# A change to a kernel

A Trainium2 kernel in Tile. Each change is traced through the code before it is run; then its result is given, and at the end why.

## The inputs

From the reference program:

~~~python
D_MODEL = 1024
BATCH = 1
SEQ = 1024
DEPTH = 2
N_META = 16
D_MIX = 1024
FOURIER_HEADS = 4
FOURIER_HEAD_DIM = 64
D_FOURIER = FOURIER_HEADS * FOURIER_HEAD_DIM
POOL_WINDOWS = (2, 4, 8, 16)
N_POOL_GROUPS = 4
POOL_GROUP_DIM = 64
D_POOL = N_POOL_GROUPS * POOL_GROUP_DIM
MLA_HEADS = 4
QK_NOPE_DIM = 128
QK_ROPE_DIM = 64
V_HEAD_DIM = 128
D_ATTN = MLA_HEADS * V_HEAD_DIM
Q_LORA_RANK = 384
KV_LORA_RANK = 256
ROPE_THETA = 10000.0
QUERY_BLOCK = 128
NORM_EPS = 1e-6
IN_SIZES = (D_FOURIER, D_FOURIER, D_POOL, D_POOL, Q_LORA_RANK, KV_LORA_RANK, QK_ROPE_DIM, D_ATTN)
D_IN = 2 * D_FOURIER + 2 * D_POOL + Q_LORA_RANK + KV_LORA_RANK + QK_ROPE_DIM + D_ATTN
kernel_name = "hymba_fnet_pool_mla_encoder"
_drawn_inputs = setup_inputs
def setup_inputs(seed: int = 0) -> dict:
    key = jax.random.key(seed)
    ks = jax.random.split(key, 13)
    f32 = jnp.float32
    nrm = lambda k, shape, fan: jax.random.normal(k, shape, f32) * (fan ** -0.5)
    return {
        "x": jax.random.normal(ks[0], (BATCH, SEQ, D_MODEL), f32),
        "meta_tokens": jax.random.normal(ks[1], (N_META, D_MODEL), f32),
        "norm_w": 1.0 + 0.02 * jax.random.normal(ks[2], (DEPTH, D_MODEL), f32),
        "w_in": nrm(ks[3], (DEPTH, D_MODEL, D_IN), D_MODEL),
        "fourier_w": nrm(ks[4], (DEPTH, FOURIER_HEADS, FOURIER_HEAD_DIM, FOURIER_HEAD_DIM), FOURIER_HEAD_DIM),
        "pool_w": nrm(ks[5], (DEPTH, N_POOL_GROUPS, POOL_GROUP_DIM, POOL_GROUP_DIM), POOL_GROUP_DIM),
        "pool_scale": 1.0 + 0.02 * jax.random.normal(ks[6], (DEPTH, D_POOL), f32),
        "q_norm_w": 1.0 + 0.02 * jax.random.normal(ks[7], (DEPTH, Q_LORA_RANK), f32),
        "w_uq": nrm(ks[8], (DEPTH, Q_LORA_RANK, MLA_HEADS * (QK_NOPE_DIM + QK_ROPE_DIM)), Q_LORA_RANK),
        "kv_norm_w": 1.0 + 0.02 * jax.random.normal(ks[9], (DEPTH, KV_LORA_RANK), f32),
        "w_ukv": nrm(ks[10], (DEPTH, KV_LORA_RANK, MLA_HEADS * (QK_NOPE_DIM + V_HEAD_DIM)), KV_LORA_RANK),
        "w_out": nrm(ks[11], (DEPTH, D_MIX, D_MODEL), D_MIX),
        "final_norm_w": 1.0 + 0.02 * jax.random.normal(ks[12], (D_MODEL,), f32),
    }
def setup_inputs(seed=0):
    import zlib
    import numpy as np
    out = dict(_drawn_inputs(seed))
    spreads = {}
    factors = {'norm_w': 4.224,
     'pool_scale': 7.785,
     'q_norm_w': 8.0,
     'kv_norm_w': 8.0,
     'final_norm_w': 2.888}
    for name, (base, spread) in spreads.items():
        noise = np.random.default_rng([zlib.crc32(name.encode()), seed]).standard_normal(out[name].shape)
        drawn = base * np.exp(spread * noise) if base else spread * noise
        out[name] = __import__('jax').numpy.asarray(drawn.astype(out[name].dtype))
    for name, factor in factors.items():
        out[name] = (out[name] * factor).astype(out[name].dtype)
    return out
~~~

## The kernel

This version passes the check below. Parts that the changes do not touch are left out, as marked.

~~~python
import math
from contextlib import ExitStack
import concourse.bass as bass
import concourse.tile as tile
from concourse import mybir
from concourse.masks import make_identity
from concourse._compat import with_exitstack
F32 = mybir.dt.float32
F32R = mybir.dt.float32r
AF = mybir.ActivationFunctionType
ALU = mybir.AluOpType
AX = mybir.AxisListType
P = 128
L = 1040
META = 16
DEPTH = 2
D = 1024
KC = D // P
HEADS = 4
EPS = 1e-6
SCALE = 192.0 ** -0.5
NF = 262
COL = dict(f=0, fg=256, p=512, pg=768, cq=1024, ckv=1408, kr=1664, ag=1728)
FULL = [(0, 348), (348, 348), (696, 344)]
REAL = [(0, 512), (512, 512)]
V_NORM, V_PS, V_Q, V_KV, V_FIN = 0, 16, 20, 26, 30
NVEC = 38
def fp(ap):
    return ap.bitcast(F32)
@with_exitstack
def hymba_encoder(ctx: ExitStack, tc: tile.TileContext, ht, win, wkr, vecs, fw, pw, wuq, wuk, wuv,
                  wout, cos_t, sin_t, dft_t, feat_t, fix_t, out):
    nc = tc.nc
    ctr = [0]
    def nm(s):
        ctr[0] += 1
        return f"{s}_{ctr[0]}"
    const = ctx.enter_context(tc.tile_pool(name="const", bufs=1))
    sl_pool = ctx.enter_context(tc.tile_pool(name="slabs", bufs=NSLAB))
    w_pool = ctx.enter_context(tc.tile_pool(name="weights", bufs=7))
    k2_pool = ctx.enter_context(tc.tile_pool(name="mid", bufs=NMID))
    sm_pool = ctx.enter_context(tc.tile_pool(name="small", bufs=4))
    psum = ctx.enter_context(tc.tile_pool(name="psum", bufs=6, space=bass.MemoryType.PSUM))
    dram = ctx.enter_context(tc.tile_pool(name="scratch", bufs=1, space=bass.MemoryType.DRAM))
    def slab(name, dt=F32, shape=(P, 1056)):
        return sl_pool.tile(list(shape), dt, tag="slab", name=nm(name))
    def mid(name, shape, dt=F32R):
        return k2_pool.tile(list(shape), dt, tag="mid", name=nm(name))
    def small(name, shape, bufs=4):
        return sm_pool.tile(list(shape), F32, tag=name, name=nm(name), bufs=bufs)
    def bank(tag="mm"):
        return psum.tile([P, 512], F32, tag=tag, name=nm(tag), bufs=NMM if tag == "mm" else 8 - NMM)
    def mm(o, a, b, first, last):
        nc.tensor.matmul(o, a, b, start=first, stop=last)
    def mm3(o, wh, wl, xh, xl, first, last):
        mm(o, wh, xh, first, False)
        mm(o, wh, xl, False, False)
        mm(o, wl, xh, False, last)
    def hilo(hi, lo, src):
        nc.scalar.copy(hi, src)
        nc.vector.tensor_tensor(lo, src, fp(hi), ALU.subtract)
    wide = const.tile([P, 512], F32R, name="ones")
    nc.vector.memset(fp(wide), 1.0)
    ones = wide[:, 0:P]
    warm = bank("t")
    for _ in range(NWARM):
        mm(warm, ones, wide, True, True)
    del warm
    ident = const.tile([P, P], F32, name="ident")
    make_identity(nc, ident)
    vec = const.tile([P, NVEC], F32, name="vec")
    fix = const.tile([P, 2, 16], F32, name="fix")
    turn = const.tile([P, 2], F32, name="turn")
    iv = ident[:, 0:96].rearrange("p (a t c) -> p t a c", a=3, t=2)
    def col(base, i):
        return vec[:, base + i:base + i + 1]
    jobs = []
    for l in range(DEPTH):
        for name in ("ckv", "kr", "p", "pg", "f", "fg", "ag", "cq"):
            if name == "kr":
                for hf in range(2):
                    jobs.append(("kr", wkr[l, :, 4 * hf:4 * hf + 4, :], 4, 64))
                continue
            halves = [(t, hf) for t in range({"ag": 4, "cq": 3}.get(name, 2)) for hf in range(2)]
            if l == 0 and name == "ckv":
                halves = [(0, 0), (1, 0), (0, 1), (1, 1)]
            for t, hf in halves:
# ... lines 88 to 100 left out
    raw, split = {}, {}
    pos = [0, 0, 0]
    def w_load(upto):
        while pos[0] < min(upto, len(jobs)):
            kind, src, k, m = jobs[pos[0]]
            t = w_pool.tile([P, k, m], F32, tag="raw", name=nm("wraw"), bufs=3)
            nc.sync.dma_start(t, src)
            raw[pos[0]] = t
            pos[0] += 1
    def w_split(upto):
        while pos[1] < min(upto, len(jobs)):
            i = pos[1]
            kind, src, k, m = jobs[i]
            r = raw.pop(i)
            if kind == "kr":
                t = w_pool.tile([P, k, 2 * m], F32R, tag="whl", name=nm("whl"))
                hilo(t[:, :, 0:m], t[:, :, m:2 * m], r)
                split[i] = (t, None)
            elif kind == "pair":
                t = slab("wp", F32R, (P, 2, k, m))
                hilo(t[:, 0], t[:, 1], r)
                split[i] = (t[:, 0], t[:, 1])
            else:
                hi = w_pool.tile([P, k, m], F32R, tag="whl", name=nm("whi"))
                lo = w_pool.tile([P, k, m], F32R, tag="whl", name=nm("wlo"))
                hilo(hi, lo, r)
                split[i] = (hi, lo)
            pos[1] += 1
    def w_get():
        i = pos[2]
        ahead = i + 1
        while ahead < min(i + 3, len(jobs)) and jobs[ahead][0] != "pair":
            ahead += 1
        w_load(ahead)
        w_split(ahead)
        w_load(ahead + 2)
        pos[2] += 1
        return split.pop(i)
    def inv_rms(ssq, n, count, eps_row=None, alloc=None, mul=1.0, more=()):
        alloc = alloc or slab
        v, y, t = alloc("v"), alloc("y"), alloc("nt")
        if n > 512:
            sh, sl = alloc("sh", F32R), alloc("sl", F32R)
            hilo(sh[:, :n], sl[:, :n], ssq[:, :n])
        for c0, m in (FULL if n == L else REAL if n == L - META else [(0, n)]):
            b = bank("t")
            if n > 512:
                mm(b[:, :m], ones, sh[:, c0:c0 + m], True, False)
                mm(b[:, :m], ones, sl[:, c0:c0 + m], False, True)
            else:
                parts = [ssq] + list(more)
                for i, q in enumerate(parts):
                    mm(b[:, :m], fp(ones), q[:, c0:c0 + m], i == 0, i == len(parts) - 1)
            if eps_row is None:
                nc.vector.tensor_scalar(v[:, c0:c0 + m], b[:, :m], 1.0 / count, EPS, ALU.mult, ALU.add)
            else:
                nc.vector.scalar_tensor_tensor(v[:, c0:c0 + m], b[:, :m], 1.0 / count, eps_row[:, c0:c0 + m],
                                               ALU.mult, ALU.add)
        nc.scalar.activation(y[:, :n], v[:, :n], AF.Abs_reciprocal_sqrt)
        nc.scalar.activation(t[:, :n], y[:, :n], AF.Square)
        nc.vector.scalar_tensor_tensor(t[:, :n], t[:, :n], -0.5 * mul, v[:, :n], ALU.mult, ALU.mult)
        nc.vector.scalar_tensor_tensor(y[:, :n], t[:, :n], 1.5 * mul, y[:, :n], ALU.add, ALU.mult)
        return v, y
    def add_square(acc, x, n):
        q = slab("sq")
        nc.scalar.activation(q[:, :n], x[:, :n], AF.Square)
        if acc is None:
            return q
        nc.vector.tensor_tensor(acc[:, :n], acc[:, :n], q[:, :n], ALU.add)
        return acc
    def norm_in(l, k, hh, hl, h):
        w = col(V_NORM, 8 * l + k)
        nc.scalar.activation(hh, h, AF.Copy, scale=w)
        nc.vector.scalar_tensor_tensor(hl, h, w, fp(hh), ALU.mult, ALU.subtract)
    h1_d = dram.tile([KC, P, L], F32, name="h1_d")
    part_d = [dram.tile([KC, P, L], F32, name=f"part_d{l}") for l in range(DEPTH)]
    gate_d = [dram.tile([HEADS, P, L], F32, name=f"gate_d{l}") for l in range(DEPTH)]
# ... lines 178 to 180 left out
    for i in range(2):
        kind, src, k, m = jobs[i]
        first.append((src, w_pool.tile([P, k, m], F32, tag="raw", name=nm("wraw"), bufs=3),
                      w_pool.tile([P, k, m], F32R, tag="whl", name=nm("whi")),
                      w_pool.tile([P, k, m], F32R, tag="whl", name=nm("wlo"))))
    def first_load(i, ks):
        src, r, hi, lo = first[i]
        nc.sync.dma_start(r[:, ks], src[:, ks])
    def first_split(i, ks):
        src, r, hi, lo = first[i]
        hilo(hi[:, ks], lo[:, ks], r[:, ks])
    for k in range(KC):
        h = slab("h")
        if k == 0:
            first_load(0, slice(0, 1))
        for c0, n in (FULL if k == 0 else [(0, L)]):
            nc.sync.dma_start(h[:, c0:c0 + n], ht[k, :, c0:c0 + n])
            if k == 0 and c0 == 0:
                first_load(1, slice(0, 1))
        if k == 1:
            first_load(0, slice(1, 4))
            first_load(1, slice(1, 4))
            pos[0] = 2
        hs.append(h)
        if k == 3:
            w_load(3)
    for k in range(KC):
        hh, hl = slab("hh", F32R), slab("hl", F32R)
        if k == 0:
            first_split(0, slice(0, 1))
        for c0, n in (FULL if k == 0 else [(0, L)]):
            norm_in(0, k, hh[:, c0:c0 + n], hl[:, c0:c0 + n], hs[k][:, c0:c0 + n])
            if k == 0 and c0 == 0:
                first_split(1, slice(0, 1))
        HH.append((hh, hl))
        if k == 0:
            for src, r, hi, lo in first:
                nc.gpsimd.tensor_copy(hi[:, 1, 0:1], fp(hh[:, 1000:1001]))
            first_split(0, slice(1, 4))
            first_split(1, slice(1, 4))
            for i in range(2):
                split[i] = first[i][2:]
            pos[1] = 2
            del first
    for h in hs:
        ssq = add_square(ssq, h, L)
    hs = []
    nc.sync.dma_start(fix, fix_t)
    for l in range(DEPTH):
        off = 0 if l == 0 else META
        NQ = L - off
        CQ = FULL if l == 0 else REAL
        h_src = ht if l == 0 else h1_d
        def in_tile(chunks, o0, evac):
            bs = [bank() for _ in chunks]
            for hf in range(2):
                hi, lo = w_get()
                for (c0, n), b in zip(chunks, bs):
                    for kk in range(4):
# ... lines 240 to 245 left out
            for (c0, n), b in zip(chunks, bs):
                evac(b[:, :n], c0, n)
        def run(gen):
            for _ in gen:
                pass
        def raw_tile(chunks, o0):
            z = slab("z")
            return z, in_tile(chunks, o0, lambda b, c0, n: nc.scalar.copy(z[:, c0:c0 + n], b))
        def scaled_tile(chunks, o0, shift=0, fn=None):
            z = slab("u")
            def evac(b, c0, n):
                o = z[:, shift + c0:shift + c0 + n]
                nc.vector.tensor_tensor(o, b, R[:, o0 + c0:o0 + c0 + n], ALU.mult)
                if fn is not None:
                    nc.scalar.activation(o, o, fn)
            return z, in_tile(chunks, o0, evac)
        def tile_now(pair):
            run(pair[1])
            return pair[0]
        zk = []
        if l == 0:
            zk = [slab("z"), slab("z")]
            bs = [[bank() for _ in FULL] for _ in range(2)]
            for hf in range(2):
                ws = [w_get(), w_get()]
# ... lines 271 to 276 left out
            for z, bt in zip(zk, bs):
                for (c0, n), b in zip(FULL, bt):
                    nc.scalar.copy(z[:, c0:c0 + n], b[:, :n])
            del ws, bs
            vh, R = inv_rms(ssq, L, D)
        else:
            zk.append(tile_now(raw_tile(FULL, 0)))
            vh, R = inv_rms(ssq, L, D)
            zk.append(tile_now(raw_tile(FULL, 0)))
        er = slab("er")
        nc.vector.tensor_scalar(er[:, :L], vh[:, :L], EPS, None, ALU.mult)
        s = add_square(add_square(None, zk[0], L), zk[1], L)
        del vh, ssq
        kz = slab("kz")
        ktmp = slab("ktmp")
        bs = [bank() for _ in FULL]
        for hf in range(2):
            t, _ = w_get()
            for ci, (c0, n) in enumerate(FULL):
                for kk in range(4):
                    k = 4 * hf + kk
                    b = bs[ci]
                    if k == 0:
                        mm(b[:, :n], t[:, kk, :], HH[k][0][:, c0:c0 + n], True, False)
                    mm(b[0:64, :n], t[:, kk, 0:64], HH[k][1][:, c0:c0 + n], False, False)
                    if k > 0:
                        mm(b[:, :n], t[:, kk, :], HH[k][0][:, c0:c0 + n], False, k == KC - 1)
        for (c0, n), b in zip(FULL, bs):
# ... lines 305 to 315 left out
        def normed(z, s, n, count, wbase, er_ap, mul=1.0):
            _, rr = inv_rms(s, n, count, er_ap, mul=mul)
            for i, zz in enumerate(z):
                nc.vector.scalar_tensor_tensor(zz[:, :n], zz[:, :n], col(wbase, i), rr[:, :n], ALU.mult, ALU.mult)
        def parts_of(z, n):
            res = []
            for zz in z:
                hi, lo = slab("ch", F32R), slab("cl", F32R)
                hilo(hi[:, :n], lo[:, :n], zz[:, :n])
                res.append((hi, lo))
            return res
# ... lines 327 to 372 left out
        MIX = [None] * 4
        def split_mix(i, m):
            hi, lo = slab("mh", F32R), slab("ml", F32R)
            hilo(hi[:, :NQ], lo[:, :NQ], m[:, :NQ])
            MIX[i] = (hi, lo)
        def pool_mix(j):
            m = slab("pm")
            hi, lo = yp[j]
            for c0, n in CQ:
                b = bank()
                mm3(b[:, :n], pwh[:, j, :], pwl[:, j, :], hi[:, off + c0:off + c0 + n], lo[:, off + c0:off + c0 + n],
                    True, True)
                nc.vector.scalar_tensor_tensor(m[:, c0:c0 + n], b[:, :n], col(V_PS, 2 * l + j), PG[j][:, c0:c0 + n],
                                               ALU.mult, ALU.mult)
            split_mix(2 + j, m)
            yp[j] = PG[j] = None
        FH = []
# ... lines 390 to 403 left out
        PG.append(tile_now(scaled_tile(CQ, off, fn=AF.Silu)))
        yp.append(windows(0))
        PG.append(tile_now(scaled_tile(CQ, off, fn=AF.Silu)))
# ... lines 407 to 411 left out
        FG = [tile_now(scaled_tile(CQ, off, fn=AF.Silu))]
# ... lines 413 to 423 left out
        for part in range(2):
# ... lines 425 to 429 left out
        FG.append(tile_now(scaled_tile(CQ, off, fn=AF.Silu)))
        Y = [slab("y0"), slab("y1")]
# ... lines 432 to 524 left out
        for t in range(3):
# ... lines 526 to 528 left out
            if t == 0:
                CK = parts_of(zk, L)
                del zk
            if t == 1:
                KRH, KRL = slab("krh", F32R), slab("krl", F32R)
                hilo(KRH[:, :L], KRL[:, :L], ka[:, :L])
                del ka
        del HH, z
        def nope(src, kc, chunks, name):
            hi, lo = slab(name + "h", F32R), slab(name + "l", F32R)
            wh, wl = w_get()
            for c0, n in chunks:
                b = bank()
                for k in range(kc):
                    mm3(b[:, :n], wh[:, k, :], wl[:, k, :], src[k][0][:, c0:c0 + n], src[k][1][:, c0:c0 + n],
                        k == 0, k == kc - 1)
                hilo(hi[:, c0:c0 + n], lo[:, c0:c0 + n], b[:, :n])
            return hi, lo
        KN = [nope(CK, 2, FULL, "kn") for _ in range(HEADS)]
        for o in range(KC):
# ... lines 549 to 559 left out
            if o == 0:
                normed(zq, s, NQ, 384, V_Q + 3 * l, er[:, off:off + NQ], SCALE)
                del s, er
            if o == 3:
                CQN = parts_of(zq, NQ)
                del zq
        del MIX
        cs, sn = slab("cos"), slab("sin")
        nc.sync.dma_start(cs[:, :NQ], cos_t[:, off:off + NQ])
# ... lines 569 to 571 left out
        w1, w2 = w_get(), w_get()
        for c0, n in CQ:
            r = slice(c0, c0 + n)
            b1, b2 = bank(), bank()
            for b, (wh, wl) in ((b1, w1), (b2, w2)):
                for k in range(3):
                    mm3(b[:, :n], wh[:, k, :], wl[:, k, :], CQN[k][0][:, r], CQN[k][1][:, r], k == 0, k == 2)
            nc.vector.tensor_tensor(q1[:, r], b1[:, :n], cs[:, r], ALU.mult)
            nc.vector.tensor_tensor(tb[:, r], b1[:, :n], sn[:, r], ALU.mult)
            nc.vector.tensor_tensor(ta[:, r], b2[:, :n], sn[:, r], ALU.mult)
            nc.vector.tensor_tensor(q2[:, r], b2[:, :n], cs[:, r], ALU.mult)
        nc.vector.tensor_tensor(q1[:, :NQ], q1[:, :NQ], ta[:, :NQ], ALU.subtract)
        nc.vector.tensor_tensor(q2[:, :NQ], q2[:, :NQ], tb[:, :NQ], ALU.add)
        del ta, tb, cs, sn
        parts = []
        for q in (q1, q2):
            hi, lo = slab("qrh", F32R), slab("qrl", F32R)
            hilo(hi[:, :NQ], lo[:, :NQ], q[:, :NQ])
            parts += [hi, lo]
        del q1, q2, q, hi, lo
        QR = []
        for h in range(HEADS):
            t = slab("qr", F32R)
            for i, src in enumerate(parts):
                nc.sync.dma_start(fp(t[32 * i:32 * i + 32, :NQ]), fp(src[32 * h:32 * h + 32, :NQ]))
            QR.append(t)
        del parts, src, t
        crh = const.tile([P, 2, 96], F32R, name=nm("crh"), tag="crh")
        crl = const.tile([P, 2, 96], F32R, name=nm("crl"), tag="crl")
        for i, t in enumerate((crh, crl)):
            for k in range(2):
                for r in range(0, 96, 16):
                    nc.vector.tensor_copy(t[:, k, r:r + 16], fp(CK[k][i][:, 1024:1040]))
        wv = [w_get() for _ in range(2)]
        VV = []
        vr = [const.tile([96, 512], F32R, name=nm("vr"), tag=f"vr{t}") for t in range(2)]
# ... lines 608 to 610 left out
        for c in range(9):
            b = bank()
            m = 96 if c == 8 else P
            for k in range(2):
# ... lines 615 to 619 left out
            if c == 8:
                for t in range(2):
                    nc.scalar.activation(vr[t], b[0:96, :], AF.Copy, scale=turn[0:96, t:t + 1])
                    nc.vector.scalar_tensor_tensor(vr[t][64:96, :], b[64:96, :], turn[64:96, t:t + 1],
                                                   fp(vr[t][64:96, :]), ALU.mult, ALU.subtract)
            else:
                v = slab("v", F32R, (P, 2, 512))
                hilo(v[:, 0, :], v[:, 1, :], b)
                VV.append(v)
        del CK, wv
        QN = [nope(CQN, 3, CQ, "qn") for _ in range(2)]
        groups = [(h, g, [256 * g, 256 * g + P]) for h in range(HEADS) for g in range(4)]
        def scores(h, c):
            qs = slice(c, c + P)
            (qh, ql), (kh, kl) = QN[h], KN[h]
            mx = small("mx", [P, 4])
            bs = []
            for i, (c0, n) in enumerate(FULL):
                ks = slice(c0, c0 + n)
                o = bank()[:, :n]
                mm(o, qh[:, qs], kh[:, ks], True, False)
                mm(o, qh[:, qs], kl[:, ks], False, False)
                mm(o, ql[:, qs], kh[:, ks], False, False)
                mm(o, QR[h][:, qs], KRH[:, ks], False, False)
                mm(o, QR[h][:, qs], KRL[:, ks], False, True)
                nc.vector.tensor_reduce(mx[:, i:i + 1], o, AX.X, ALU.max)
                bs.append(o)
            nc.vector.tensor_reduce(mx[:, 3:4], mx[:, 0:3], AX.X, ALU.max, negate=True)
            return P, mx, bs
        def rest_parts():
            q3, qr3 = mid("q3", [P, 4, P]), mid("qr3", [P, 64])
            nc.gpsimd.memset(fp(q3), 0.0)
            for h in range(HEADS):
                r = slice(16 * h, 16 * h + 16)
                nc.gpsimd.tensor_copy(q3[:, h, 16 * h:16 * h + 16], fp(QN[h][0][:, 1024:1040]))
                nc.gpsimd.tensor_copy(q3[:, h, 64 + 16 * h:80 + 16 * h], fp(QN[h][1][:, 1024:1040]))
                nc.gpsimd.tensor_copy(qr3[:, r], fp(QR[h][:, 1024:1040]))
            return q3, qr3
        def scores_rest(parts):
            q3, qr3 = parts
            mx = small("mx", [P, 4])
            s3, bs = slab("s3"), []
            for i, (c0, n) in enumerate(FULL):
                ks = slice(c0, c0 + n)
                b = bank()
                o, s = b[0:64, :n], s3[0:64, ks]
                for h in range(HEADS):
                    if h == 0:
                        mm(b[:, :n], q3[:, h, :], KN[h][0][:, ks], True, False)
                    mm(o, q3[:, h, 0:64], KN[h][1][:, ks], False, False)
                mm(o, qr3, KRH[:, ks], False, False)
                mm(o, qr3, KRL[:, ks], False, False)
                for h in range(1, HEADS):
                    mm(b[:, :n], q3[:, h, :], KN[h][0][:, ks], False, h == HEADS - 1)
                nc.scalar.copy(s, b[64:128, :n])
                nc.vector.tensor_tensor(s, o, s, ALU.add)
                nc.vector.tensor_reduce(mx[0:64, i:i + 1], s, AX.X, ALU.max)
                bs.append(s)
            nc.vector.tensor_reduce(mx[0:64, 3:4], mx[0:64, 0:3], AX.X, ALU.max, negate=True)
            return 64, mx, bs, s3
        def transposes_rest(p):
            t3 = sm_pool.tile([P, 2, 8, 64], F32R, tag="t3", name=nm("t3"), bufs=1)
            r3 = sm_pool.tile([16, 2, 64], F32R, tag="r3", name=nm("r3"), bufs=1)
            b = bank("t")
            bv = b.rearrange("p (a c) -> p a c", a=8)
            for kc in range(8):
                nc.tensor.transpose(bv[:, kc, :], p[0:64, kc * P:(kc + 1) * P], ident[0:64, 0:64])
            hilo(t3[:, 0], t3[:, 1], bv)
            b = bank("t")
            nc.tensor.transpose(b[0:16, 0:64], p[0:64, 1024:1040], ident[0:64, 0:64])
            hilo(r3[:, 0, :], r3[:, 1, :], b[0:16, 0:64])
            return t3, r3
        def soft(sc, rem=None):
            m, mx, bs, *own = sc
            p = own[0] if own else slab("p")
            sums = small("sums", [P, 4])
            for i, (c0, n) in enumerate(FULL):
                nc.scalar.activation(p[0:m, c0:c0 + n], bs[i], AF.Exp, bias=mx[0:m, 3:4],
                                     accum_out=sums[0:m, i:i + 1])
            nc.vector.tensor_reduce(sums[0:m, 3:4], sums[0:m, 0:3], AX.X, ALU.add)
            nc.vector.reciprocal(sums[0:m, 3:4], sums[0:m, 3:4])
            if rem is None:
                nc.vector.tensor_scalar(p[0:m, :L], p[0:m, :L], sums[0:m, 3:4], None, ALU.mult)
            else:
                nc.scalar.activation(rem, p[:, 1024:1040], AF.Copy, scale=sums[:, 3:4])
                nc.vector.tensor_scalar(p[:, :1024], p[:, :1024], sums[:, 3:4], None, ALU.mult)
            return p
        def transposes(grp, which):
            h, g, rem, ps, pt = grp
            extra = l == 0 and g == 3
            hr = slice(16 * h, 16 * h + 16)
            for kp in which:
                b = bank("t")
                if kp == 4:
                    nc.tensor.transpose(b[0:32, 0:P], rem, ident)
                    pr = sm_pool.tile([96, P], F32R, tag="pr", name=nm("pr"), bufs=2)
                    nc.scalar.copy(pr[0:32, :], b[0:32, 0:P])
                    nc.scalar.copy(pr[64:96, :], fp(pr[0:32, :]))
                    nc.vector.tensor_tensor(pr[32:64, :], b[0:32, 0:P], fp(pr[0:32, :]), ALU.subtract)
                    pt[4] = [pr]
                    if extra:
                        pe_ = sm_pool.tile([96, 16], F32R, tag="pe", name=nm("pe"), bufs=1)
                        nc.gpsimd.memset(fp(pe_), 0.0)
                        for r, i in ((0, 0), (32, 1), (64, 0)):
                            nc.gpsimd.tensor_copy(pe_[r:r + 16, :], fp(rest[1][:, i, hr]))
                        pt[4].append(pe_)
                    continue
                hi, lo = mid("pth", [P, 2, 272]), mid("ptl", [P, 2, 272])
                bv = b.rearrange("p (a c) -> p a c", a=2)
                for a in range(2):
                    kc = 2 * kp + a
                    for t in range(2):
                        nc.tensor.transpose(bv[:, a, t * P:(t + 1) * P], ps[t][:, kc * P:(kc + 1) * P], ident)
                hilo(hi[:, :, 0:256], lo[:, :, 0:256], bv)
                if extra:
                    for i, t in enumerate((hi, lo)):
                        nc.gpsimd.tensor_copy(t[:, :, 256:272], fp(rest[0][:, i, 2 * kp:2 * kp + 2, hr]))
                pt[kp] = (hi, lo)
        gate, mixa, WP = {}, {}, []
        def values(grp):
            h, g, _, _, pt = grp
            c = 256 * g
            n = min(256 if l or g < 3 else 272, NQ - c)
            if h not in mixa:
                mixa[h] = (slab("mah", F32R), slab("mal", F32R))
            b = bank()
            vs = slice(h * P, h * P + P)
            for kc in range(8):
                ph, pl = pt[kc // 2][0][:, kc % 2, 0:n], pt[kc // 2][1][:, kc % 2, 0:n]
                mm(b[:, :n], VV[kc][:, 0, vs], ph, kc == 0, False)
                mm(b[:, :n], VV[kc][:, 0, vs], pl, False, False)
                mm(b[:, :n], VV[kc][:, 1, vs], ph, False, False)
            mm(b[:, 0:P], vr[0][:, vs], pt[4][0], False, False)
            if n > 256:
                mm(b[:, 256:n], vr[0][:, vs], pt[4][1], False, False)
            mm(b[:, P:256], vr[1][:, vs], pt[4][0], False, True)
            m = small("om", [P, 272], 2)
            nc.vector.tensor_tensor(m[:, :n], b[:, :n], gate[h][:, c:c + n], ALU.mult)
            hi, lo = mixa[h]
            hilo(hi[:, c:c + n], lo[:, c:c + n], m[:, :n])
        CO = [(0, 256), (256, 256), (512, 264), (776, 264)] if l == 0 else [(256 * i, 256) for i in range(4)]
        last = l + 1 == DEPTH
        HN, ssn, sq_end = [], None, []
        def out_mm(ci, o):
            c0, n = CO[ci]
            b = bank()
            for k in range(4):
                mm3(b[:, :n], WP[o][0][:, k, :], WP[o][1][:, k, :], mixa[k][0][:, c0:c0 + n],
                    mixa[k][1][:, c0:c0 + n], k == 0, k == 3)
            return b
        def out_load(ci, q):
            c0, n = CO[ci]
            t = slab("hq", shape=(P, 4, 264))
            nc.sync.dma_start(t[:, :, :n], part_d[l][4 * q:4 * q + 4, :, c0:c0 + n].rearrange("o p n -> p o n"))
            return t
        def out_evac(ci, o, b, t):
            c0, n = CO[ci]
            cs_ = slice(c0, c0 + n)
            h = t[:, o % 4, :n]
            nc.vector.tensor_tensor(h, h, b[:, :n], ALU.add)
            if not last:
                norm_in(l + 1, o, HN[o][0][:, cs_], HN[o][1][:, cs_], h)
            if o == 0:
                nc.scalar.activation(ssn[:, cs_], h, AF.Square)
            else:
                q = mid("sq", [P, 272], F32)
                nc.scalar.activation(q[:, :n], h, AF.Square)
                if last and ci == 3 and o >= 6:
                    sq_end.append(q)
                    return
                eng = nc.vector if last and ci == 3 else nc.gpsimd
                eng.tensor_tensor(ssn[:, cs_], ssn[:, cs_], q[:, :n], ALU.add)
            if last and ci < 3:
                nc.scalar.activation(h, h, AF.Copy, scale=col(V_FIN, o))
            if not last and o % 4 == 3:
                nc.sync.dma_start(h1_d[o - 3:o + 1, :, cs_].rearrange("o p n -> p o n"), t[:, :, :n])
        def final_rms(ci):
            c0, n = CO[ci]
            return inv_rms(ssn[:, c0:c0 + n], n, D, more=sq_end, alloc=lambda s_, dt=F32: mid(s_, [P, 272], dt))[1]
        def final_out(ci, ts, r):
            c0, n = CO[ci]
            for o in range(KC):
                h = ts[o // 4][:, o % 4, :n]
                eng = nc.gpsimd if ci == 2 or o in (1, 3, 5) else nc.vector
                eng.tensor_tensor(h, h, r[:, :n], ALU.mult)
                if o % 2 == 1:
                    nc.sync.dma_start(out[o - 1:o + 1, :, c0:c0 + n].rearrange("o p n -> p o n"),
                                      ts[o // 4][:, o % 4 - 1:o % 4 + 1, :n])
        prev, pend, rest = None, None, None
        for gi, (h, g, tiles) in enumerate(groups):
            if g == 0:
                gate[h] = slab("gate")
                nc.sync.dma_start(gate[h][:, :NQ], gate_d[l][h, :, :NQ])
            cur = (h, g, small("rm", [P, 32], 3), [], [None] * 5)
            sc = scores(h, tiles[0])
            if gi == 0:
                cur[3].append(soft(sc, cur[2][:, 0:16]))
                QN.append(nope(CQN, 3, CQ, "qn"))
            if pend is not None:
                values(pend)
                if pend[1] == 3:
                    gate.pop(pend[0])
            if gi > 0:
                cur[3].append(soft(sc, cur[2][:, 0:16]))
            if prev is not None:
                transposes(prev, (0, 1))
            sc = scores(h, tiles[1])
            if gi == 0:
                QN.append(nope(CQN, 3, CQ, "qn"))
                del CQN
                if l == 0:
                    rest = rest_parts()
            if prev is not None:
                transposes(prev, (2, 3, 4))
                prev[3].clear()
            cur[3].append(soft(sc, cur[2][:, 16:32]))
            if l == 0 and gi == 2:
                rest = soft(scores_rest(rest))
            if l == 0 and gi == 3:
                rest = transposes_rest(rest)
            if g == 3:
                QN[h] = KN[h] = QR[h] = None
            if gi >= 12:
                WP += [w_get(), w_get()]
            pend, prev = prev, cur
        del QN, KN, QR, KRH, KRL
        values(pend)
        tq = out_load(0, 0)
        early = [out_mm(0, o) for o in range(3)]
        transposes(prev, (0, 1, 2, 3, 4))
        prev[3].clear()
        early.append(out_mm(0, 3))
        values(prev)
        del VV, prev, cur, pend, rest
        gate.clear()
        if not last:
            HN += [(slab("hh", F32R), slab("hl", F32R)) for _ in range(KC)]
        ssn = slab("ssq")
        fin, r = None, None
        for ci in range(4):
            ts = []
            for o in range(KC):
                if o % 4 == 0:
                    t = tq if tq is not None else out_load(ci, o // 4)
                    tq = None
                    ts.append(t)
                b = early.pop(0) if early else out_mm(ci, o)
                out_evac(ci, o, b, t)
                if o == 1 and fin is not None:
                    r = final_rms(ci - 1)
            if last:
                if fin is not None:
                    final_out(ci - 1, fin, r)
                fin = ts
            del t, ts
        if last:
            for o in range(KC):
                h = fin[o // 4][:, o % 4, :CO[3][1]]
                nc.scalar.activation(h, h, AF.Copy, scale=col(V_FIN, o))
            final_out(3, fin, final_rms(3))
        else:
            HH, ssq = HN, ssn
        del mixa, WP, HN, ssn, fin, r
NSLAB = 36
NMID = 10
NMM = 6
NWARM = 9
TILE_OF = dict(f=0, fg=2, p=4, pg=6, cq=8, ckv=11, ag=13)
def _tables():
    import numpy as np
    def parts(x):
        hi = x.astype(np.float32)
        def r12(v):
            m, e = np.frexp(v)
            return np.ldexp(np.rint(m * 4096.0) / 4096.0, e)
        hi = r12(x)
        lo = r12(x - hi)
        return hi.astype(np.float32), lo.astype(np.float32)
    inv = np.float32(1.0) / (10000.0 ** (np.arange(0, 64, 2) / 64)).astype(np.float32)
    ang = (np.arange(L, dtype=np.float32)[:, None] * inv[None, :]).astype(np.float64)
    cos_t = np.tile(np.cos(ang).astype(np.float32).T, (4, 1))
    sin_t = np.tile(np.sin(ang).astype(np.float32).T, (4, 1))
    n = np.arange(261)
    dft = np.zeros((4, 261, 2, NF), np.float32)
    half = np.where((n == 0) | (n == 260), 0.5, 1.0)[:, None]
    for ty in range(4):
        odd = ty % 2
        k = 2 * np.arange(260 if odd else 261) + odd
        th = 2.0 * np.pi * ((n[:, None] * k[None, :]) % L) / L
        t = (np.cos(th) if ty < 2 else np.sin(th)) * half
        t[np.abs(t) < 1e-12] = 0.0
        dft[ty, :, 0, :len(k)], dft[ty, :, 1, :len(k)] = parts(t)
    main = np.zeros((4, 3, P, 2, NF), np.float32)
    main[:, 0:2] = dft[:, 0:256].reshape(4, 2, P, 2, NF)
    for ty in range(4):
        e = 5 * (ty % 2)
        for r, i in ((0, 0), (32, 0), (64, 1)):
            main[ty, 2, r + e:r + e + 5, 0] = dft[ty, 256:261, i]
    dft = main
    c = np.arange(64)
    th = 2.0 * np.pi * ((c[:, None] * c[None, :]) % 64) / 64
    feat = np.zeros((P, 2, P), np.float32)
    nrm = 1.0 / math.sqrt(L * 64)
    for b in range(2):
        feat[64 * b:64 * b + 64, 0, 64 * b:64 * b + 64] = np.cos(th) * nrm
        feat[64 * b:64 * b + 64, 1, 64 * b:64 * b + 64] = np.sin(th) * nrm
    fix = np.ones((P, 2, 16), np.float32)
    for g, w in enumerate((2, 4, 8, 16)):
        r = slice(64 * (g % 2), 64 * (g % 2) + 64)
        for s in range(16):
            i = s if s < 8 else L - 16 + s
            cnt = min(i + w // 2, L) - max(i - w // 2, 0)
            fix[r, g // 2, s] = w / cnt
    return dict(cos_t=cos_t, sin_t=sin_t, dft_t=dft, feat_t=feat, fix_t=fix)
def layout(x, meta_tokens, norm_w, w_in, fourier_w, pool_w, pool_scale, q_norm_w, w_uq, kv_norm_w, w_ukv,
# ... lines 935 to 941 left out
    for name, c0 in starts.items():
        for t in range(cnt.get(name, 2)):
            win[:, TILE_OF[name] + t] = w4[..., c0 + P * t:c0 + P * t + P].transpose(0, 2, 1, 3)
    wkr = w4[..., 1664:1728].transpose(0, 2, 1, 3)
    def cols(v):
        return v.reshape(-1, P).T
    vecs = np.concatenate([cols(norm_w), cols(pool_scale), cols(q_norm_w), cols(kv_norm_w), cols(final_norm_w)], 1)
    fw = np.zeros((DEPTH, 2, P, P), np.float32)
    pw = np.zeros((DEPTH, 2, P, P), np.float32)
    for j in range(2):
        for b in range(2):
            s = slice(64 * b, 64 * b + 64)
            fw[:, j, s, s] = fourier_w[:, 2 * j + b]
            pw[:, j, s, s] = pool_w[:, 2 * j + b]
# ... lines 956 to 966 left out
_INS = ["ht", "win", "wkr", "vecs", "fw", "pw", "wuq", "wuk", "wuv", "wout", "cos_t", "sin_t", "dft_t", "feat_t",
        "fix_t"]
def kernel(**inputs):
# ... lines 970 to 975 left out
    for name in _INS:
        a = np.ascontiguousarray(lay[name])
        arrays[f"in_{name}"] = a
        args.append(nc.dram_tensor(f"in_{name}", a.shape, mybir.dt.from_np(a.dtype), kind="ExternalInput").ap())
    args.append(nc.dram_tensor("out_0", (KC, P, L - META), F32, kind="ExternalOutput").ap())
# ... lines 981 to 986 left out
~~~

## The check

Each version is built for the chip and then run in the instruction-level simulator with its race detector on. The run must end, and the outputs must be finite and agree with the reference within bounds. A version can fail by a data race, a semaphore race, a deadlock, NaN or inf, wrong values, a read of memory that it has not written, or a refusal by the build. The simulator fills memory that was never written with NaN and refuses most reads of bytes that still belong to an earlier tile. Tile gives a tile its slot at its first write; tiles of one tag take their slots in the order in which the code first writes them, while other ready work may be reordered; a deadlock over slots is found when the kernel is built.

## Change 1, to the kernel above

~~~diff
--- before.py
+++ after.py
@@ -38,18 +38,28 @@
     const = ctx.enter_context(tc.tile_pool(name="const", bufs=1))
     sl_pool = ctx.enter_context(tc.tile_pool(name="slabs", bufs=NSLAB))
     w_pool = ctx.enter_context(tc.tile_pool(name="weights", bufs=7))
-    k2_pool = ctx.enter_context(tc.tile_pool(name="mid", bufs=NMID))
     sm_pool = ctx.enter_context(tc.tile_pool(name="small", bufs=4))
-    psum = ctx.enter_context(tc.tile_pool(name="psum", bufs=6, space=bass.MemoryType.PSUM))
     dram = ctx.enter_context(tc.tile_pool(name="scratch", bufs=1, space=bass.MemoryType.DRAM))
     def slab(name, dt=F32, shape=(P, 1056)):
         return sl_pool.tile(list(shape), dt, tag="slab", name=nm(name))
+    phase = []
+    def open_phase(name, bufs):
+        cms = [tc.tile_pool(name=nm(name), bufs=bufs, reuse_waits="tile"),
+               tc.tile_pool(name=nm(name + "_psum"), bufs=2, space=bass.MemoryType.PSUM, reuse_waits="tile")]
+        phase[:] = [name, cms] + [c.__enter__() for c in cms]
+    def close_phase():
+        for c in reversed(phase[1]):
+            c.__exit__(None, None, None)
     def mid(name, shape, dt=F32R):
-        return k2_pool.tile(list(shape), dt, tag="mid", name=nm(name))
+        return phase[2].tile(list(shape), dt, tag="mid", name=nm(name))
+    def pbuf(name, shape, dt=F32R):
+        return phase[2].tile(list(shape), dt, tag="part", name=nm(name), bufs=NPART)
     def small(name, shape, bufs=4):
         return sm_pool.tile(list(shape), F32, tag=name, name=nm(name), bufs=bufs)
     def bank(tag="mm"):
-        return psum.tile([P, 512], F32, tag=tag, name=nm(tag), bufs=NMM if tag == "mm" else 8 - NMM)
+        front = phase[0] == "front"
+        tag = tag if front else "mm"
+        return phase[3].tile([P, 512], F32, tag=tag, name=nm(tag), bufs=(6 if front else 4) if tag == "mm" else 2)
     def mm(o, a, b, first, last):
         nc.tensor.matmul(o, a, b, start=first, stop=last)
     def mm3(o, wh, wl, xh, xl, first, last):
@@ -59,6 +69,7 @@
     def hilo(hi, lo, src):
         nc.scalar.copy(hi, src)
         nc.vector.tensor_tensor(lo, src, fp(hi), ALU.subtract)
+    open_phase("front", NMID)
     wide = const.tile([P, 512], F32R, name="ones")
     nc.vector.memset(fp(wide), 1.0)
     ones = wide[:, 0:P]
@@ -227,6 +238,8 @@
     hs = []
     nc.sync.dma_start(fix, fix_t)
     for l in range(DEPTH):
+        if l > 0:
+            open_phase("front", NMID)
         off = 0 if l == 0 else META
         NQ = L - off
         CQ = FULL if l == 0 else REAL
@@ -628,6 +641,9 @@
                 VV.append(v)
         del CK, wv
         QN = [nope(CQN, 3, CQ, "qn") for _ in range(2)]
+        b = b1 = b2 = o = None
+        close_phase()
+        open_phase("back", NSQ)
         groups = [(h, g, [256 * g, 256 * g + P]) for h in range(HEADS) for g in range(4)]
         def scores(h, c):
             qs = slice(c, c + P)
@@ -647,7 +663,8 @@
             nc.vector.tensor_reduce(mx[:, 3:4], mx[:, 0:3], AX.X, ALU.max, negate=True)
             return P, mx, bs
         def rest_parts():
-            q3, qr3 = mid("q3", [P, 4, P]), mid("qr3", [P, 64])
+            q3 = phase[2].tile([P, 5, P], F32R, tag="q3", name=nm("q3"), bufs=1)
+            qr3, q3 = q3[:, 4, 0:64], q3[:, 0:4, :]
             nc.gpsimd.memset(fp(q3), 0.0)
             for h in range(HEADS):
                 r = slice(16 * h, 16 * h + 16)
@@ -704,37 +721,47 @@
                 nc.scalar.activation(rem, p[:, 1024:1040], AF.Copy, scale=sums[:, 3:4])
                 nc.vector.tensor_scalar(p[:, :1024], p[:, :1024], sums[:, 3:4], None, ALU.mult)
             return p
-        def transposes(grp, which):
+        def transposes(grp):
             h, g, rem, ps, pt = grp
-            extra = l == 0 and g == 3
-            hr = slice(16 * h, 16 * h + 16)
-            for kp in which:
-                b = bank("t")
-                if kp == 4:
-                    nc.tensor.transpose(b[0:32, 0:P], rem, ident)
-                    pr = sm_pool.tile([96, P], F32R, tag="pr", name=nm("pr"), bufs=2)
-                    nc.scalar.copy(pr[0:32, :], b[0:32, 0:P])
-                    nc.scalar.copy(pr[64:96, :], fp(pr[0:32, :]))
-                    nc.vector.tensor_tensor(pr[32:64, :], b[0:32, 0:P], fp(pr[0:32, :]), ALU.subtract)
-                    pt[4] = [pr]
-                    if extra:
-                        pe_ = sm_pool.tile([96, 16], F32R, tag="pe", name=nm("pe"), bufs=1)
-                        nc.gpsimd.memset(fp(pe_), 0.0)
-                        for r, i in ((0, 0), (32, 1), (64, 0)):
-                            nc.gpsimd.tensor_copy(pe_[r:r + 16, :], fp(rest[1][:, i, hr]))
-                        pt[4].append(pe_)
-                    continue
-                hi, lo = mid("pth", [P, 2, 272]), mid("ptl", [P, 2, 272])
-                bv = b.rearrange("p (a c) -> p a c", a=2)
-                for a in range(2):
-                    kc = 2 * kp + a
+            for kq in range(2):
+                b = phase[3].tile([P, 2, 512], F32, tag="tt", name=nm("tt"), bufs=2)
+                for a in range(4):
+                    ks = slice((4 * kq + a) * P, (4 * kq + a + 1) * P)
                     for t in range(2):
-                        nc.tensor.transpose(bv[:, a, t * P:(t + 1) * P], ps[t][:, kc * P:(kc + 1) * P], ident)
-                hilo(hi[:, :, 0:256], lo[:, :, 0:256], bv)
-                if extra:
-                    for i, t in enumerate((hi, lo)):
-                        nc.gpsimd.tensor_copy(t[:, :, 256:272], fp(rest[0][:, i, 2 * kp:2 * kp + 2, hr]))
-                pt[kp] = (hi, lo)
+                        for r in range(2):
+                            rows = slice(64 * r, 64 * r + 64)
+                            o = b[:, r, 64 * (2 * a + t):64 * (2 * a + t) + 64]
+                            nc.tensor.transpose(o, ps[t][rows, ks], ident[rows, rows])
+                pt[kq] = b
+        def evict(grp, kq):
+            h, g, rem, ps, pt = grp
+            b = pt[kq]
+            hi, lo = pbuf("pth", [P, 4, 272]), pbuf("ptl", [P, 4, 272])
+            hv = hi[:, :, 0:256].rearrange("p a (t c) -> p a t c", t=2)
+            lv = lo[:, :, 0:256].rearrange("p a (t c) -> p a t c", t=2)
+            for r in range(2):
+                cols = slice(64 * r, 64 * r + 64)
+                hilo(hv[:, :, :, cols], lv[:, :, :, cols], b[:, r, :].rearrange("p (a t c) -> p a t c", a=4, t=2))
+            if l == 0 and g == 3:
+                for i, t in enumerate((hi, lo)):
+                    nc.gpsimd.tensor_copy(t[:, :, 256:272], fp(rest[0][:, i, 4 * kq:4 * kq + 4, 16 * h:16 * h + 16]))
+            pt[kq] = (hi, lo)
+        def last_keys(grp, b=None):
+            h, g, rem, ps, pt = grp
+            b = bank() if b is None else b
+            nc.tensor.transpose(b[0:32, 0:P], rem, ident)
+            pr = sm_pool.tile([96, P], F32R, tag="pr", name=nm("pr"), bufs=2)
+            nc.scalar.copy(pr[0:32, :], b[0:32, 0:P])
+            nc.scalar.copy(pr[64:96, :], fp(pr[0:32, :]))
+            nc.vector.tensor_tensor(pr[32:64, :], b[0:32, 0:P], fp(pr[0:32, :]), ALU.subtract)
+            pt[2] = [pr]
+            if l == 0 and g == 3:
+                pe_ = sm_pool.tile([96, 16], F32R, tag="pe", name=nm("pe"), bufs=1)
+                nc.gpsimd.memset(fp(pe_), 0.0)
+                for r, i in ((0, 0), (32, 1), (64, 0)):
+                    nc.gpsimd.tensor_copy(pe_[r:r + 16, :], fp(rest[1][:, i, 16 * h:16 * h + 16]))
+                pt[2].append(pe_)
+            ps.clear()
         gate, mixa, WP = {}, {}, []
         def values(grp):
             h, g, _, _, pt = grp
@@ -745,14 +772,18 @@
             b = bank()
             vs = slice(h * P, h * P + P)
             for kc in range(8):
-                ph, pl = pt[kc // 2][0][:, kc % 2, 0:n], pt[kc // 2][1][:, kc % 2, 0:n]
+                if kc == 4:
+                    yield
+                ph, pl = (q[:, kc % 4, 0:n] for q in pt[kc // 4])
                 mm(b[:, :n], VV[kc][:, 0, vs], ph, kc == 0, False)
                 mm(b[:, :n], VV[kc][:, 0, vs], pl, False, False)
                 mm(b[:, :n], VV[kc][:, 1, vs], ph, False, False)
-            mm(b[:, 0:P], vr[0][:, vs], pt[4][0], False, False)
+                if kc % 4 == 3:
+                    ph = pl = pt[kc // 4] = None
+            mm(b[:, 0:P], vr[0][:, vs], pt[2][0], False, False)
             if n > 256:
-                mm(b[:, 256:n], vr[0][:, vs], pt[4][1], False, False)
-            mm(b[:, P:256], vr[1][:, vs], pt[4][0], False, True)
+                mm(b[:, 256:n], vr[0][:, vs], pt[2][1], False, False)
+            mm(b[:, P:256], vr[1][:, vs], pt[2][0], False, True)
             m = small("om", [P, 272], 2)
             nc.vector.tensor_tensor(m[:, :n], b[:, :n], gate[h][:, c:c + n], ALU.mult)
             hi, lo = mixa[h]
@@ -795,7 +826,7 @@
                 nc.sync.dma_start(h1_d[o - 3:o + 1, :, cs_].rearrange("o p n -> p o n"), t[:, :, :n])
         def final_rms(ci):
             c0, n = CO[ci]
-            return inv_rms(ssn[:, c0:c0 + n], n, D, more=sq_end, alloc=lambda s_, dt=F32: mid(s_, [P, 272], dt))[1]
+            return inv_rms(ssn[:, c0:c0 + n], n, D, more=sq_end, alloc=lambda s_, dt=F32: pbuf(s_, [P, 272], dt))[1]
         def final_out(ci, ts, r):
             c0, n = CO[ci]
             for o in range(KC):
@@ -805,34 +836,38 @@
                 if o % 2 == 1:
                     nc.sync.dma_start(out[o - 1:o + 1, :, c0:c0 + n].rearrange("o p n -> p o n"),
                                       ts[o // 4][:, o % 4 - 1:o % 4 + 1, :n])
-        prev, pend, rest = None, None, None
+        def turn_over(grp):
+            transposes(grp)
+            evict(grp, 0)
+            last_keys(grp)
+        prev, pend, rest, gen = None, None, None, iter(())
         for gi, (h, g, tiles) in enumerate(groups):
             if g == 0:
                 gate[h] = slab("gate")
                 nc.sync.dma_start(gate[h][:, :NQ], gate_d[l][h, :, :NQ])
-            cur = (h, g, small("rm", [P, 32], 3), [], [None] * 5)
+            cur = (h, g, small("rm", [P, 32], 3), [], [None] * 3)
             sc = scores(h, tiles[0])
+            if pend is not None:
+                evict(pend, 1)
+                gen = values(pend)
+                next(gen)
+            cur[3].append(soft(sc, cur[2][:, 0:16]))
             if gi == 0:
-                cur[3].append(soft(sc, cur[2][:, 0:16]))
                 QN.append(nope(CQN, 3, CQ, "qn"))
-            if pend is not None:
-                values(pend)
-                if pend[1] == 3:
-                    gate.pop(pend[0])
-            if gi > 0:
-                cur[3].append(soft(sc, cur[2][:, 0:16]))
-            if prev is not None:
-                transposes(prev, (0, 1))
+            if gi == 1:
+                turn_over(prev)
             sc = scores(h, tiles[1])
+            run(gen)
+            if pend is not None and pend[1] == 3:
+                gate.pop(pend[0])
+            cur[3].append(soft(sc, cur[2][:, 16:32]))
             if gi == 0:
                 QN.append(nope(CQN, 3, CQ, "qn"))
                 del CQN
                 if l == 0:
                     rest = rest_parts()
-            if prev is not None:
-                transposes(prev, (2, 3, 4))
-                prev[3].clear()
-            cur[3].append(soft(sc, cur[2][:, 16:32]))
+            if gi > 1:
+                turn_over(prev)
             if l == 0 and gi == 2:
                 rest = soft(scores_rest(rest))
             if l == 0 and gi == 3:
@@ -843,13 +878,17 @@
                 WP += [w_get(), w_get()]
             pend, prev = prev, cur
         del QN, KN, QR, KRH, KRL
-        values(pend)
         tq = out_load(0, 0)
-        early = [out_mm(0, o) for o in range(3)]
-        transposes(prev, (0, 1, 2, 3, 4))
-        prev[3].clear()
-        early.append(out_mm(0, 3))
-        values(prev)
+        early = [out_mm(0, 0)]
+        evict(pend, 1)
+        run(values(pend))
+        transposes(prev)
+        evict(prev, 0)
+        early.append(out_mm(0, 1))
+        last_keys(prev, phase[3].tile([P, 2, 512], F32, tag="tt", name=nm("tt"), bufs=2)[:, 0, :])
+        evict(prev, 1)
+        run(values(prev))
+        del gen
         del VV, prev, cur, pend, rest
         gate.clear()
         if not last:
@@ -880,9 +919,13 @@
         else:
             HH, ssq = HN, ssn
         del mixa, WP, HN, ssn, fin, r
+        b = h = None
+        sq_end.clear()
+        close_phase()
 NSLAB = 36
 NMID = 10
-NMM = 6
+NSQ = 3
+NPART = 4
 NWARM = 9
 TILE_OF = dict(f=0, fg=2, p=4, pg=6, cq=8, ckv=11, ag=13)
 def _tables():
~~~

### Trace

1. The diff in order.
 - Pools: `k2_pool` and `psum` go. `open_phase`/`close_phase` create a SBUF pool and a PSUM pool per phase.
 - `mid` moves to the phase pool, and `pbuf` is new (tag "part", 4 slots).
 - `bank`: front has "mm" 6 and "t" 2; back has "mm" 4.
 - The front phase opens before `wide` and again at l = 1. It closes after the first two QN, then back opens with `NSQ` = 3.
 - `rest_parts`: `q3` and `qr3` share one [P,5,P] tile.
 - `transposes`, `evict` and `last_keys` replace the five-part `transposes`. Tag "tt" is [P,2,512], 2 slots.
 - `values` becomes a generator with a yield at kc = 4.
 - `final_rms` takes its tiles from "part".
 - Group loop: order changed. `soft` of the second tile now precedes the fourth `nope` and the turnover.
 - Tail: two early out tiles instead of four, and `last_keys` uses a "tt" tile.
 - End of layer: names dropped, phase closed.

2. PSUM capacity. Front: 6 + 2 = 8 banks. Back: "mm" 4, plus "tt" at 2·512·4 = 4096 B = 2 banks, times 2 = 4; the sum is 8. Each output of `transposes` is 64 columns inside one bank, so none of them crosses a bank.

3. SBUF space, in bytes.
 - Slabs 36·4224 = 152064.
 - Weights, taken at 2048 each, 10·2048 = 20480.
 - Small: 128 + 128 + 2176 + 384 + 4096 + 512 + 1024 + 64 = 8512.
 - Printed const, about 8512.
 - Back phase: part 4·4352 = 17408, mid 3·1088 = 3264, q3 2560, giving 23232.
 - The sum is 212800, against about 208 KiB. It fits only narrowly on printed lines. Part of the jobs lines is left out, so the total cannot be made final.

4. New transposes. `ps[t][rows, ks]` with rows 64r..64r+63 is [64,128], and `ident[rows, rows]` is the matching [64,64] block on the same partitions. The output is [128,64] at `b[:, r, 64*(2a+t)]`. `evict` reads `b[:, r, :]` as (a t c) and puts c at 64r..64r+63 of each 128 columns, which restores row order. r = 0 and r = 1 are different row tiles, and they write different banks, as the Trainium skill's PSUM page requires of row tiles. This mapping is right.

5. "part" slots. gi = 2: `evict(pend, 1)` brings the held tiles to 4. The first half of `values` frees two and the second half frees two, then `evict(prev, 0)` takes two. The last trip is the same. `final_rms` takes three of four. "tt": `evict(pend, 1)` frees the older tile before the next pair. At the tail `last_keys` takes the slot that `evict(prev, 0)` freed. Both close.

6. The loop now runs with 4 "mm" banks and 36 slabs. Can gi = 0 run? Slabs live on entering the loop: KN 4·2 = 8, QR 4, KRH/KRL 2, VV 8, CQN 3·2 = 6, QN 2·2 = 4, in all 32. First writes of tag "slab" then follow in code order:
 - `gate[0]`: 33.
 - p0 in `soft(sc, cur[2][:, 0:16])`: 34.
 - the third QN, hi and lo: 36, the pool full.
 - p1 in `soft(sc, cur[2][:, 16:32])`: this needs a 37th slot.
 - the fourth QN, hi and lo.

7. Which slab can be freed before p1 is written?
 - KN, QR and KR are read by later scores.
 - VV and gate are read by `values` of group 0 and later.
 - p0 is read by `transposes(prev)` at gi = 1. Those go into the same "tt" tiles as the transposes of p1, and the kq = 1 reads of p0 need only "tt" slots and p0. This needs checking in the next step.
 - CQN is read by the fourth `nope`, which comes after p1 in code order.

8. p0 first. Inside `transposes` the loop over t alternates `ps[0]` and `ps[1]`. Only the t = 0 pieces are ready without p1. Even if every t = 0 piece were hoisted, they follow `scores` of gi = 1. Tile gi = 1's `scores(h, tiles[0])` needs three "mm" banks, but PE work of group 0's transposes does not read them, so hoisting p0's reads would be conceivable on dependencies alone. However, both p0 and p1 feed one tile list, and the two "tt" tiles are first written by kq 0, a 0, t 0 and kq 1, a 0, t 0. A t = 0 write into a "tt" bank already touched has write order behind the t = 1 writes before it in the same bank region's accesses: TensorE keeps MATMULs in program order, so the t = 1 piece, which waits on p1, stands between the first and second t = 0 pieces. Relying on p0 being freed would require reordering across that chain.

9. CQN next. It can be freed if the fourth `nope` runs all its matmuls into PSUM before any `hilo` writes its slabs. At l = 0, CQ = FULL has three chunks, so this takes three "mm" banks. Bank order: `scores(h, tiles[1])` takes three banks, and they are released only when the exps of `soft` have read them. Those exps write p1, which has no slot. With "mm" at 4, one bank is left. Chunk 0 of the fourth `nope` gets it. Its `hilo` must write the fourth QN's slabs, which come after p1 in the tag, so that bank is not emptied. Chunks 1 and 2 get no bank, and CQN keeps its readers.

10. Does the older order show that this count is sound? There the fourth QN was written before p1: 36 + 2 = 38 slabs wanted, with three score banks held. It could proceed because 6 "mm" banks gave three more, so all three chunks finished, CQN's six slabs came free and `hilo` followed. The count of 36 agrees with that code, and it used exactly 6 banks. The change takes two of them away and puts p1 in front.

11. The ring is closed: exp into p1 waits for a slab; the slab waits for CQN's last reads; these wait for "mm" banks; those banks wait for the exp. At l = 1 CQ has two chunks and again one bank, so the same ring is there.

12. Remaining places. At gi = 2: 31 + prev p 2 + p0 + mixa 2 = 36, and p1 wants a 37th; the transposes of `prev` need only "tt" and free the two older p slabs, so this one can be resolved by reordering. `run(gen)` on `iter(())` is harmless at gi = 0 and 1. Tail: early 2 + `values` 1 = 3 of 4 banks. `sq_end` holds 2 of 3 mids.

13. Weighing. Layout, row tiles and the part/tt counts hold; space is narrow but fits on printed lines. The slab and bank ring in gi = 0 is independent of timing, with p0's early release the only doubtful escape. The forecast is a deadlock over slots found at the build.

Verdict before the run: it deadlocks (chance of passing: 14 in 100).

### Result

The version deadlocked.

~~~text
DeadlockException: Deadlock detected!
Tile pe_753_4644 (needed by I-4645, InstMemset from kernel.py::760) is waiting for a slot of tag 'pe' of pool 'small' (bufs=1); all of that tag's slots are held by pe_657_4038.
Tile wraw_853_5263 (needed by I-5264, InstDMACopy from kernel.py::118) is waiting for a slot of tag 'raw' of pool 'weights' (bufs=3); all of that tag's slots are held by wraw_517_3161, wraw_525_3205, wraw_851_5258.
Tile p_548_3347 (needed by I-3349, InstActivation from kernel.py::714) is waiting for a slot of tag 'slab' of pool 'slabs' (bufs=36); all of that tag's slots are held by ch_426_2684, ch_428_2688, ch_430_2692, cl_427_2685, cl_429_2689, cl_431_2693, gate_531_3251, knh_358_2314, knh_366_2349, knh_374_2384, knh_382_2419, knl_359_2315, knl_367_2350, knl_375_2385, knl_383_2420, krh_345_2216, krl_346_2217, p_537_3277, qnh_513_3155, qnh_521_3199, qnh_539_3286, qnl_514_3156, qnl_522_3200, qnl_540_3287, qr_482_3002, qr_483_3007, qr_484_3012, qr_485_3017, v_497_3071, v_499_3081, v_501_3091, v_503_3101, v [cut]
Tile mm_553_3370 (needed by I-3371, InstMatmult from kernel.py::64) is waiting for a slot of tag 'mm' of pool 'back_psum_530' (bufs=4); all of that tag's slots are held by mm_545_3325, mm_546_3332, mm_547_3339, mm_552_3358.
If the tiles on a line above must be live at the same time, raise bufs= for their tag or give some of them another tag.
  line 1024, in kernel: with tile.TileContext(nc, schedule_with_timeline_sim=True) as tc:
~~~

## Trying a fix

Steps 6 and 9 to 11 found this fault. `p_548` lacks a slab; the six `ch`/`cl` tiles are `CQN`. `mm_553` is the fourth `nope`'s second chunk; `mm_545` to `mm_547` are scores, and `mm_552` is chunk 0. CQN must be read out before those scores take banks.

~~~diff
--- before.py
+++ after.py
@@ -855,4 +855,6 @@
             if gi == 0:
                 QN.append(nope(CQN, 3, CQ, "qn"))
+                QN.append(nope(CQN, 3, CQ, "qn"))
+                del CQN
             if gi == 1:
                 turn_over(prev)
@@ -863,6 +865,4 @@
             cur[3].append(soft(sc, cur[2][:, 16:32]))
             if gi == 0:
-                QN.append(nope(CQN, 3, CQ, "qn"))
-                del CQN
                 if l == 0:
                     rest = rest_parts()
~~~

The fourth `nope` now needs three of four free "mm" banks, so all chunks read CQN; its six slabs come free, the fourth QN takes two, and p1 brings 33. At gi = 2 and 3 a 37th slab is wanted, but the transposes of `prev` need only "tt" and can run first. The `pe` and `wraw` waits should follow the ring. The risks are the narrow SBUF total and a value or race fault that the deadlock hid. Chance of passing: 77 in 100.

The patched version passed the check.

The run confirms that the ring at `gi == 0` is gone and that the waits for `pe` and `raw` no longer deadlock the build; the patched version was not run on a chip. The patch cures the fault and gives up issuing the second `scores` ahead of the fourth `nope`. "needs three of four free "mm" banks" holds at l = 0; at l = 1 it is two. At `gi == 3` the count at l = 1 is again 37: 31, `mixa` 2, the two p slabs of `prev`, p0 and p1. At l = 0 `s3` is still held too, so p0 is already the 37th and p1 the 38th; the transposes of `prev` free two.

## Why change 1 failed

Deciding rule, from the task's slot rule: slots of one tag go out in first-write order, so the fourth QN's slabs queue behind p1, and a bank that only their `hilo` can empty stays held meanwhile.

Before the change the fourth `nope` stood ahead of that `soft`, and `NMM = 6` gave three score banks plus three chunks; CQN was then read out with the scores still in their banks. By the same count the cut to four banks closes a ring even in the older order: the fourth QN finds 36 slabs held, its `nope` has one bank for its chunks, and p1, which would release the score banks, queues behind it. No run shows that order with four banks.

On a chip. The build stops while the instructions are being ordered, so no program exists and nothing reaches a chip.

The trace in hindsight. The forecast was right, by the real cause. Steps 6, 9 and 11 decided it.

Step 1 is false in "now precedes the fourth `nope` and the turnover": at `gi == 1`, `turn_over(prev)` stands before `scores(h, tiles[1])`, so it comes first there.

Step 8 rested on a guess about dependency tracking inside a "tt" bank, and leaned on TensorE's execution order for a build-time question. The result settles that p0 (`p_537`) was still held.

Step 3's total, 212800 bytes, recounts but rests partly on left-out lines; the patched version was built, so the space sufficed. Step 12's wait at `gi == 2`, 36 held and a 37th wanted, is also in the patched version and resolves there. Step 11's ring at l = 1 is not shown by a message of its own.

To carry over. When a change moves a slab-writing step ahead of the last reader of other slabs, or cuts the PSUM banks that such a reader needs, count the held slots at that point and check that the reader can finish all its chunks in the banks left over.
